# Mamba mixer: the group-norm sums of squares move into the next group's batch of output matmuls

A Trainium2 kernel in Tile, reviewed for correctness before it was run.

## The reference

~~~python
import math
import jax, jax.numpy as jnp
from jax import lax
import numpy as np
D_MODEL = 1024
BATCH = 1
SEQ = 512
DEPTH = 2
N_MIXERS = 2
N_A_LAYERS = (DEPTH + N_MIXERS - 1) // N_MIXERS
N_B_LAYERS = DEPTH // N_MIXERS
ATTN_HEAD_DIM = 128
ATTN_HEADS = D_MODEL // ATTN_HEAD_DIM
MOBA_BLOCK = 256
MOBA_TOPK = 3
Q_CHUNK = 128
ROPE_THETA = 10000.0
SSM_EXPAND = 2
SSM_D_INNER = SSM_EXPAND * D_MODEL
SSM_HEAD_DIM = 64
SSM_HEADS = SSM_D_INNER // SSM_HEAD_DIM
SSM_GROUPS = 8
SSM_HEADS_PER_GROUP = SSM_HEADS // SSM_GROUPS
SSM_STATE = 128
SSM_CONV = 4
SSM_CHUNK = 128
SSM_CONV_DIM = SSM_D_INNER + 2 * SSM_GROUPS * SSM_STATE
SSM_IN_DIM = SSM_D_INNER + SSM_CONV_DIM + SSM_HEADS
D_FF = 2816
EPS = 1e-6
kernel_name = "moba_mamba2_macaron_hybrid"
def rms_norm(x, g):
    xf = x.astype(jnp.float32)
    y = xf * lax.rsqrt(jnp.mean(xf * xf, axis=-1, keepdims=True) + EPS)
    return (y * g.astype(jnp.float32)).astype(x.dtype)
def swiglu(x, w_gate, w_up, w_down):
    return (jax.nn.silu(x @ w_gate) * (x @ w_up)) @ w_down
def rope(x, positions):
    half = x.shape[-1] // 2
    inv_freq = ROPE_THETA ** (-jnp.arange(half, dtype=jnp.float32) / half)
    ang = positions.astype(jnp.float32)[..., None] * inv_freq
    cos = jnp.cos(ang)[:, :, None, :]
    sin = jnp.sin(ang)[:, :, None, :]
    xf = x.astype(jnp.float32)
    x1, x2 = xf[..., :half], xf[..., half:]
    out = jnp.concatenate([x1 * cos - x2 * sin, x2 * cos + x1 * sin], axis=-1)
    return out.astype(x.dtype)
def moba_mixer(h, positions, w_qkv, q_gain, k_gain, w_o):
    bsz, seq, _ = h.shape
    H, Dh, BS = ATTN_HEADS, ATTN_HEAD_DIM, MOBA_BLOCK
    qkv = (h @ w_qkv).reshape(bsz, seq, 3, H, Dh)
    q = rope(rms_norm(qkv[:, :, 0], q_gain), positions)
    k = rope(rms_norm(qkv[:, :, 1], k_gain), positions)
    v = qkv[:, :, 2]
    q = jnp.swapaxes(q, 1, 2)
    k = jnp.swapaxes(k, 1, 2)
    v = jnp.swapaxes(v, 1, 2)
    n_blk = -(-seq // BS)
    pad = n_blk * BS - seq
    k = jnp.pad(k, ((0, 0), (0, 0), (0, pad), (0, 0)))
    v = jnp.pad(v, ((0, 0), (0, 0), (0, pad), (0, 0)))
    kb = k.reshape(bsz, H, n_blk, BS, Dh)
    vb = v.reshape(bsz, H, n_blk, BS, Dh)
    n_sel = min(MOBA_TOPK, n_blk - 1)
    q_blk = jnp.arange(seq) // BS
    scale = Dh ** -0.5
    if n_sel > 0:
        k_mean = jnp.mean(kb.astype(jnp.float32), axis=3)
        gate = jnp.einsum('bhtd,bhnd->bhtn', q.astype(jnp.float32), k_mean)
        past = jnp.arange(n_blk)[None, :] < q_blk[:, None]
        gate = jnp.where(past, gate, -jnp.inf)
        _, sel_idx = lax.top_k(gate, n_sel)
        sel_valid = sel_idx < q_blk[:, None]
    n_qc = seq // Q_CHUNK
    head_ix = jnp.arange(H)[:, None, None]
    def one_chunk(s):
        b = s // n_qc
        t0 = (s % n_qc) * Q_CHUNK
        qc = lax.dynamic_slice_in_dim(lax.dynamic_index_in_dim(q, b, 0, False), t0, Q_CHUNK, 1)
        kb_b = lax.dynamic_index_in_dim(kb, b, 0, False)
        vb_b = lax.dynamic_index_in_dim(vb, b, 0, False)
        own = t0 // BS
        k_own = lax.dynamic_index_in_dim(kb_b, own, 1, False)
        v_own = lax.dynamic_index_in_dim(vb_b, own, 1, False)
        q_pos = t0 + jnp.arange(Q_CHUNK)
        k_pos = own * BS + jnp.arange(BS)
        s_own = jnp.einsum('hqd,hkd->hqk', qc, k_own).astype(jnp.float32) * scale
        s_own = jnp.where(k_pos[None, :] <= q_pos[:, None], s_own, -jnp.inf)
        if n_sel == 0:
            p = jax.nn.softmax(s_own, axis=-1).astype(v_own.dtype)
            return jnp.einsum('hqk,hkd->hqd', p, v_own)
        idx = lax.dynamic_slice_in_dim(lax.dynamic_index_in_dim(sel_idx, b, 0, False), t0, Q_CHUNK, 1)
        valid = lax.dynamic_slice_in_dim(lax.dynamic_index_in_dim(sel_valid, b, 0, False), t0, Q_CHUNK, 1)
        k_sel = kb_b[head_ix, idx]
        v_sel = vb_b[head_ix, idx]
        s_sel = jnp.einsum('hqd,hqjkd->hqjk', qc, k_sel).astype(jnp.float32) * scale
        s_sel = jnp.where(valid[..., None], s_sel, -jnp.inf).reshape(H, Q_CHUNK, n_sel * BS)
        p = jax.nn.softmax(jnp.concatenate([s_sel, s_own], axis=-1), axis=-1).astype(v_own.dtype)
        p_sel = p[..., :n_sel * BS].reshape(H, Q_CHUNK, n_sel, BS)
        p_own = p[..., n_sel * BS:]
        return (jnp.einsum('hqjk,hqjkd->hqd', p_sel, v_sel)
                + jnp.einsum('hqk,hkd->hqd', p_own, v_own))
    o = lax.map(one_chunk, jnp.arange(bsz * n_qc))
    o = o.reshape(bsz, n_qc, H, Q_CHUNK, Dh).transpose(0, 1, 3, 2, 4).reshape(bsz, seq, H * Dh)
    return o @ w_o
def ssd_chunked(xdt, a_dt, bm, cm):
    bsz, seq = xdt.shape[:2]
    G, R, P, N, CH = SSM_GROUPS, SSM_HEADS_PER_GROUP, SSM_HEAD_DIM, SSM_STATE, SSM_CHUNK
    nc = seq // CH
    x = xdt.reshape(bsz, nc, CH, G, R, P)
    a = a_dt.reshape(bsz, nc, CH, G, R).transpose(0, 3, 4, 1, 2)
    bc = bm.reshape(bsz, nc, CH, G, N)
    cc = cm.reshape(bsz, nc, CH, G, N)
    a_cs = jnp.cumsum(a, axis=-1)
    tril = jnp.tril(jnp.ones((CH, CH), dtype=bool))
    seg = a_cs[..., :, None] - a_cs[..., None, :]
    L = jnp.exp(jnp.where(tril, seg, -jnp.inf))
    cb = jnp.einsum('bclgn,bcsgn->bgcls', cc, bc)
    y_diag = jnp.einsum('bgrcls,bcsgrp->bclgrp', cb[:, :, None] * L, x)
    decay = jnp.exp(a_cs[..., -1:] - a_cs)
    states = jnp.einsum('bclgn,bgrcl,bclgrp->bcgrpn', bc, decay, x)
    chunk_decay = jnp.exp(a_cs[..., -1])
    def step(hs, inp):
        st, dec = inp
        return hs * dec[..., None, None] + st, hs
    h0 = jnp.zeros((bsz, G, R, P, N), dtype=jnp.float32)
    _, prev = lax.scan(step, h0, (jnp.moveaxis(states, 1, 0), jnp.moveaxis(chunk_decay, -1, 0)))
    prev = jnp.moveaxis(prev, 0, 1)
    y_off = jnp.einsum('bclgn,bcgrpn,bgrcl->bclgrp', cc, prev, jnp.exp(a_cs))
    return (y_diag + y_off).reshape(bsz, seq, G * R, P)
def mamba2_mixer(h, w_in, conv_w, conv_b, dt_bias, a_log, d_skip, norm_g, w_out):
    bsz, seq, _ = h.shape
    DI, G, N, H, P = SSM_D_INNER, SSM_GROUPS, SSM_STATE, SSM_HEADS, SSM_HEAD_DIM
    proj = h @ w_in
    z = proj[..., :DI]
    xbc = proj[..., DI:DI + SSM_CONV_DIM]
    dt = proj[..., DI + SSM_CONV_DIM:]
    xbc = lax.conv_general_dilated(xbc, conv_w[:, None, :], window_strides=(1,),
                                   padding=[(SSM_CONV - 1, 0)],
                                   dimension_numbers=('NWC', 'WIO', 'NWC'),
                                   feature_group_count=SSM_CONV_DIM)
    xbc = jax.nn.silu(xbc + conv_b)
    xs = xbc[..., :DI].reshape(bsz, seq, H, P).astype(jnp.float32)
    bm = xbc[..., DI:DI + G * N].reshape(bsz, seq, G, N).astype(jnp.float32)
    cm = xbc[..., DI + G * N:].reshape(bsz, seq, G, N).astype(jnp.float32)
    dt = jax.nn.softplus(dt.astype(jnp.float32) + dt_bias.astype(jnp.float32))
    a = -jnp.exp(a_log.astype(jnp.float32))
    y = ssd_chunked(xs * dt[..., None], dt * a, bm, cm)
    y = y + d_skip.astype(jnp.float32)[:, None] * xs
    y = y.reshape(bsz, seq, DI) * jax.nn.silu(z.astype(jnp.float32))
    yg = y.reshape(bsz, seq, G, DI // G)
    yg = yg * lax.rsqrt(jnp.mean(yg * yg, axis=-1, keepdims=True) + EPS)
    y = yg.reshape(bsz, seq, DI) * norm_g.astype(jnp.float32)
    return y.astype(h.dtype) @ w_out
def setup_inputs(seed: int = 0) -> dict:
    key = jax.random.key(seed)
    ks = jax.random.split(key, 26)
    f32 = jnp.float32
    def nrm(k, shape, fan_in):
        return jax.random.normal(k, shape, f32) * (fan_in ** -0.5)
    def gain(k, shape):
        return 1.0 + 0.05 * jax.random.normal(k, shape, f32)
    dt_init = jnp.exp(jax.random.uniform(ks[20], (N_B_LAYERS, SSM_HEADS), f32)
                      * (math.log(0.1) - math.log(0.001)) + math.log(0.001))
    dt_init = jnp.maximum(dt_init, 1e-4)
    return {
        "x": jax.random.normal(ks[0], (BATCH, SEQ, D_MODEL), f32),
        "positions": jnp.broadcast_to(jnp.arange(SEQ, dtype=jnp.int32), (BATCH, SEQ)),
        "ffn1_norm": gain(ks[1], (DEPTH, D_MODEL)),
        "ffn1_w_gate": nrm(ks[2], (DEPTH, D_MODEL, D_FF), D_MODEL),
        "ffn1_w_up": nrm(ks[3], (DEPTH, D_MODEL, D_FF), D_MODEL),
        "ffn1_w_down": nrm(ks[4], (DEPTH, D_FF, D_MODEL), D_FF),
        "mix_norm": gain(ks[5], (DEPTH, D_MODEL)),
        "ffn2_norm": gain(ks[6], (DEPTH, D_MODEL)),
        "ffn2_w_gate": nrm(ks[7], (DEPTH, D_MODEL, D_FF), D_MODEL),
        "ffn2_w_up": nrm(ks[8], (DEPTH, D_MODEL, D_FF), D_MODEL),
        "ffn2_w_down": nrm(ks[9], (DEPTH, D_FF, D_MODEL), D_FF),
        "attn_w_qkv": nrm(ks[10], (N_A_LAYERS, D_MODEL, 3 * D_MODEL), D_MODEL),
        "attn_q_norm": gain(ks[11], (N_A_LAYERS, ATTN_HEAD_DIM)),
        "attn_k_norm": gain(ks[12], (N_A_LAYERS, ATTN_HEAD_DIM)),
        "attn_w_o": nrm(ks[13], (N_A_LAYERS, D_MODEL, D_MODEL), D_MODEL),
        "ssm_w_in": nrm(ks[14], (N_B_LAYERS, D_MODEL, SSM_IN_DIM), D_MODEL),
        "ssm_conv_w": nrm(ks[15], (N_B_LAYERS, SSM_CONV, SSM_CONV_DIM), SSM_CONV),
        "ssm_conv_b": 0.02 * jax.random.normal(ks[16], (N_B_LAYERS, SSM_CONV_DIM), f32),
        "ssm_dt_bias": dt_init + jnp.log(-jnp.expm1(-dt_init)),
        "ssm_a_log": jnp.log(jax.random.uniform(ks[17], (N_B_LAYERS, SSM_HEADS), f32, 1.0, 16.0)),
        "ssm_d": 1.0 + 0.1 * jax.random.normal(ks[18], (N_B_LAYERS, SSM_HEADS), f32),
        "ssm_norm": gain(ks[19], (N_B_LAYERS, SSM_D_INNER)),
        "ssm_w_out": nrm(ks[21], (N_B_LAYERS, SSM_D_INNER, D_MODEL), SSM_D_INNER),
    }
def reference(x, positions, ffn1_norm, ffn1_w_gate, ffn1_w_up, ffn1_w_down, mix_norm,
              ffn2_norm, ffn2_w_gate, ffn2_w_up, ffn2_w_down,
              attn_w_qkv, attn_q_norm, attn_k_norm, attn_w_o,
              ssm_w_in, ssm_conv_w, ssm_conv_b, ssm_dt_bias, ssm_a_log, ssm_d, ssm_norm, ssm_w_out):
    for i in range(DEPTH):
        x = x + 0.5 * swiglu(rms_norm(x, ffn1_norm[i]), ffn1_w_gate[i], ffn1_w_up[i], ffn1_w_down[i])
        h = rms_norm(x, mix_norm[i])
        j = i // N_MIXERS
        if i % N_MIXERS == 0:
            x = x + moba_mixer(h, positions, attn_w_qkv[j], attn_q_norm[j], attn_k_norm[j], attn_w_o[j])
        else:
            x = x + mamba2_mixer(h, ssm_w_in[j], ssm_conv_w[j], ssm_conv_b[j], ssm_dt_bias[j],
                                 ssm_a_log[j], ssm_d[j], ssm_norm[j], ssm_w_out[j])
        x = x + 0.5 * swiglu(rms_norm(x, ffn2_norm[i]), ffn2_w_gate[i], ffn2_w_up[i], ffn2_w_down[i])
    return x
_drawn_inputs = setup_inputs
def setup_inputs(seed=0):
    import zlib
    import numpy as np
    out = dict(_drawn_inputs(seed))
    spreads = {}
    factors = {'attn_q_norm': 5.864, 'attn_k_norm': 6.826, 'ssm_conv_b': 3.043}
    for name, (base, spread) in spreads.items():
        noise = np.random.default_rng([zlib.crc32(name.encode()), seed]).standard_normal(out[name].shape)
        drawn = base * np.exp(spread * noise) if base else spread * noise
        out[name] = __import__('jax').numpy.asarray(drawn.astype(out[name].dtype))
    for name, factor in factors.items():
        out[name] = (out[name] * factor).astype(out[name].dtype)
    return out
~~~

## The kernel before

This version passed the check below.

Parts that the change does not touch are left out, as marked.

~~~python
from contextlib import ExitStack
import concourse.bass as bass
import concourse.tile as tile
from concourse import mybir
from concourse._compat import with_exitstack
F = mybir.dt.float32
FR = mybir.dt.float32r
BF = mybir.dt.bfloat16
I32 = mybir.dt.int32
AF = mybir.ActivationFunctionType
OP = mybir.AluOpType
AX = mybir.AxisListType
D, T, DFF = 1024, 512, 2816
KT = D // 128
TT = T // 128
NH = DFF // 128
HALF = NH // 2
EPS = 1e-6
HEADS, DH = 8, 128
G, R, P, N = 8, 4, 64, 128
DI = 2048
SH = 32
CW = 3
WARM = 22
FIRST = (("w", 0, 256), ("x", 0), ("w", 256, 512), ("x", 1), ("w", 512, 1024), ("x", 2), ("x", 3), ("w", 1024, 1536),
         ("x", 4), ("x", 5), ("w", 1536, 2048), ("x", 6), ("x", 7))
GROUPS = (((0, 6), (6, 10), (10, 14), (14, 18), (18, 22)), ((0, 4), (4, 8), (8, 12), (12, 16), (16, 22)), ((0, 4), (4, 8), (8, 12), (12, 16), (16, 22)), ((0, 4), (4, 8), (8, 12), (12, 16), (16, 22)))
ATTN = (("qk", 0), ("v", 0), ("qk", 1), ("qk", 2), ("qk", 3), ("v", 1), ("wo", 0), ("wo", 1))
SSM = (("x", 0), ("z", 0), ("x", 1), ("z", 1), ("x", 2), ("z", 2), ("x", 3), ("z", 3), ("out", 0), ("x", 4), ("z", 4), ("x", 5), ("z", 5),
       ("x", 6), ("x", 7), ("z", 6), ("z", 7), ("out", 1), ("out", 2), ("out", 3))
MAIN, EASY, URGENT = 1e6, 1e5, -1.0
LATENCY = {"PE": 0.055, "DVE": 0.036, "ACT": 0.036, "POOL": 0.08, "SP": 0.1}
SPARE = 0.25
TABLES = {AF.Silu: "silu", AF.Exp: "exp", AF.Sin: "sin"}
# ... lines 35 to 39 left out
class Op:
# ... lines 41 to 55 left out
    def cost(self):
        out = self.outs[0]
        n = out.free_size()
        m = self.method
        if self.eng == "PE":
            if m == "transpose":
                return 0.11
            if self.kw.get("tile_position"):
                return 4 * n / 2400 * out.partition_size() / 128 + 0.01
            if self.ins[0].dtype == F:
# ... lines 66 to 107 left out
class Scheduler:
    def __init__(self, sizes):
        self.clock = {"PE": 3.0, "ACT": 1.0, "DVE": 1.0, "POOL": 1.0, "SP": 1.0}
        self.pipe = 1.5
        self.room = {tag: [0.0] * n for tag, n in sizes.items()}
# ... lines 113 to 126 left out
    def step(self, task, value):
# ... lines 128 to 139 left out
        if isinstance(task.want, list) and isinstance(task.want[0], Op):
            task.eng = task.want[0].eng
            task.dep = self.ready(task.want)
            task.hold = SPARE if task.eng == "PE" and task.prio != MAIN else 0.0
    def ready(self, ops):
        t = 0.0
# ... lines 146 to 277 left out
def trunk(ctx, tc, xT, pos, consts, cols, rows, wgu, wd, wqk, wv, wo, win, wz, wdt, wout, outT):
    nc = tc.nc
    V, S, PE, GP, SP = (Instructions(e, n) for e, n in (("DVE", nc.vector), ("ACT", nc.scalar), ("PE", nc.tensor), ("POOL", nc.gpsimd), ("SP", nc.sync)))
    cst = ctx.enter_context(tc.tile_pool(name="cst", bufs=1))
    wp = ctx.enter_context(tc.tile_pool(name="wp", bufs=1))
    sl = ctx.enter_context(tc.tile_pool(name="sl", bufs=1))
    psm = ctx.enter_context(tc.tile_pool(name="psm", bufs=1, space=bass.MemoryType.PSUM))
    dram = ctx.enter_context(tc.tile_pool(name="dram", bufs=1, space=bass.MemoryType.DRAM))
    ctx.enter_context(tc.manual_schedule())
    sizes = {"slot": 53, "hs": 12, "sq": 6, "tiny": 40, "wraw": 9, "whi": 4, "wlo": 4}
    Q = Scheduler(sizes)
    spawn = Q.spawn
    def room(pool, tag, n, p=128):
        def alloc(name, dt=F):
            return Alloc(tag, lambda: pool.tile([p, n], dt, name=name, tag=tag, bufs=sizes[tag]))
        return alloc
    slot, half_slot, square = room(sl, "slot", 512), room(sl, "hs", 256), room(sl, "sq", 128)
    banks = psm.tile([128, 4096], F, name="banks")
    def bank(name, w=1):
        return Alloc(w, lambda b: banks[:, 512 * b:512 * (b + w)])
    raw_unit, hi_unit, lo_unit = room(wp, "wraw", 1024), room(wp, "whi", 1024), room(wp, "wlo", 1024)
    def tiny(name, n, dt=F):
        return Alloc("tiny", lambda: sl.tile([128, n], dt, name=name, tag="tiny", bufs=sizes["tiny"]))
# ... lines 301 to 306 left out
    def mm3(out, st, mv, start, stop):
        return [PE.matmul(out, st[0], mv[0], start=start, stop=False),
                PE.matmul(out, st[0], mv[1], start=False, stop=False),
                PE.matmul(out, st[1], mv[0], start=False, stop=stop)]
    def three(st, mv):
        return [(st[0], mv[0]), (st[0], mv[1]), (st[1], mv[0])]
# ... lines 313 to 345 left out
    PAIR = ("A11", "A12", "A21-A22", "-S2", "A12-S2", None, "A11-A21", None, "A22", None, None)
# ... lines 347 to 452 left out
    x = [cst.tile([128, T], F, name=f"x{k}") for k in range(KT)]
    colp = cst.tile([128, cols.shape[1]], F, name="colp")
    cc = cst.tile([128, consts.shape[1]], F, name="cc")
    rowp = cst.tile([128, rows.shape[0]], F, name="rowp")
    posi = cst.tile([128, TT], I32, name="posi")
# ... lines 458 to 465 left out
    ones = cst.tile([128, 128], F, name="ones")
    dtw = cst.tile([128, 256], F, name="dtw")
    nc.gpsimd.memset(ones, 1.0)
    mhalf = cst.tile([128, 4], F, name="mhalf")
    nc.gpsimd.memset(mhalf, -0.5)
# ... lines 471 to 495 left out
    class Norm:
# ... lines 497 to 513 left out
        def square(self, k, first):
            yield When(lambda: self.added == k and not (first and None in self.h))
            sq = yield slot("sq" if k else "acc")
            yield S.activation(sq, x[k], AF.Square)
            if k == 0:
                self.acc = sq
            else:
                yield (V if first or k >= KT - 1 else GP).tensor_tensor(self.acc, self.acc, sq, op=OP.add).frees(sq)
            self.added += 1
            Q.norm = not first and self.added >= KT - 1
# ... lines 524 to 554 left out
        def finish(self, broadcast=True):
            yield When(lambda: self.added == KT)
            ps = yield bank("ss")
            ops = [PE.matmul(ps[:, i:i + 1], self.acc[:, 128 * i:128 * i + 128], ones[:, 0:1], start=True, stop=True)
                   for i in range(TT)]
            yield ops[:-1] + [ops[-1].frees(self.acc)]
# ... lines 561 to 565 left out
            if broadcast:
                pb = yield bank("rbp")
                yield [PE.transpose(pb[:, 128 * i:128 * i + 128], self.r[:, i:i + 1].to_broadcast([128, 128]), ident)
                       for i in range(TT)]
                rb = yield slot("rb")
                yield S.activation(rb, pb, AF.Copy).frees(pb)
                self.rb = rb
    def wide(w, nrm, name, use, final):
        ps_ = [take(w[0]), take(w[1])]
        for i0 in (0, 2):
            ps = yield [bank(name) for _ in range(2)]
            for k in range(KT):
                p = ps_[k // 4]
# ... lines 579 to 605 left out
    def ffn(i, nrm, done, midway=None):
# ... lines 607 to 624 left out
        def plain(j, last):
            p = take(wgu[i, j])
            pg, pu = yield [bank("pg"), bank("pu")]
            if p:
                steps = [(4 * u + kk, o, 2 * u + o, 128 * kk, kk == 3) for u in range(2) for o in range(2) for kk in range(4)]
# ... lines 630 to 642 left out
        def pair(j0, j1, downs, last):
# ... lines 644 to 648 left out
            def product(nm, ps, first):
# ... lines 650 to 653 left out
                for h, w in ((0, 512), (1, 256)):
                    for o in range(2):
                        for k in range(4):
                            yield When(lambda: nrm.left[nm][k] is not None)
                            a = nrm.left[nm][k]
                            b, c = 512 * o + 128 * k, 512 * o
                            op = PE.matmul(ps[:, c:c + w], un[h][:, b:b + 128], a[:, :w], start=first and h == k == 0, stop=h == 1 and k == 3,
                                           skip_group_check=True)
                            if h and o and k == 3:
                                op.frees(*un)
# ... lines 664 to 715 left out
            for nm in order:
# ... lines 717 to 720 left out
                elif nm == "A11":
                    x_ = yield bank("px", 2)
                    yield from product(nm, x_, True)
                    spawn(read(x_, "c1", box), 6)
                elif nm == "A12":
                    z_ = yield bank("pz", 2)
                    yield from product(nm, z_, True)
                    spawn(c11(z_), 6)
                elif nm == "A21-A22":
                    y_ = yield bank("py", 2)
                    yield from product(nm, y_, True)
                    spawn(read(y_, "c5", box), 6)
# ... lines 733 to 748 left out
        def down(g, n):
            p = take(down_src(i, n, g))
            ps = yield bank("pd")
            a, b = GROUPS[i][g]
            for j in range(a, b):
# ... lines 754 to 809 left out
    def attention(nrm, done):
        scale = DH ** -0.5
        eps_ms = cst.tile([128, TT], F, name="eps_ms")
# ... lines 813 to 842 left out
        def columns(turned, tr, last):
# ... lines 844 to 848 left out
            for h in range(2):
                pts = yield [bank("ptr") for _ in range(2)]
                ops = [PE.transpose(pts[w][:, 128 * i:128 * i + 128], turned[i][:, 256 * w + 128 * h:256 * w + 128 * h + 128], ident)
                       for w in range(2) for i in range(TT)]
                if h:
# ... lines 854 to 860 left out
        def head(n, h, tr, vs):
            yield When(lambda: (0, h) in tr and (1, h) in tr)
            qT, kT = tr[0, h], tr[1, h]
            pr = []
            banks = yield [bank("psc") for _ in range(3)]
            sc = [banks[0][:, :256], banks[0][:, 256:512], banks[1][:, :384], banks[2]]
            ops = []
            for i in range(TT):
                ops += [PE.matmul(sc[i], st, mv, start=i != 1 and m == 0, stop=m == 2, skip_group_check=True)
                        for m, (st, mv) in enumerate(three(cut(qT, 128 * i, 128 * i + 128), cut(kT, 0, max(128 * i + 128, 256))))]
            ops[-1].frees(*qT, *kT)
# ... lines 872 to 885 left out
            for i in range(TT):
                op = (S.activation(pr[i][:, :128 * i + 128], pr[i][:, :128 * i + 128], AF.Copy, scale=total[:, i:i + 1]) if True else
                      V.tensor_scalar(pr[i][:, :128 * i + 128], pr[i][:, :128 * i + 128], total[:, i:i + 1], None, op0=OP.mult))
                yield op.frees(*([total] if i == 3 else []))
            pt = yield [bank("ppt") for _ in range(3)]
            place = {0: (0, 0), 1: (1, 0), 2: (2, 0), 3: (1, 384)}
            ops = []
            for j in range(TT):
                b, o = place[j]
                for i in range(j, TT):
                    ops.append(PE.transpose(pt[b][:, o + 128 * (i - j):o + 128 * (i - j) + 128],
                                            pr[i][:, 128 * j:128 * j + 128], ident))
            ops[-1].frees(*pr)
# ... lines 899 to 906 left out
            yield When(lambda: len(vs) == TT)
            po = yield bank("po")
            ops = []
            for j in range(TT):
# ... lines 911 to 924 left out
        def project(c, last):
            for m in range(2):
                p = take(wo[c, m])
                for o in range(4):
                    n = 4 * m + o
                    ps = yield bank("pwo")
                    yield unit(p, o)
                    un = units[p][o]
# ... lines 933 to 943 left out
            yield high(ps, hi, nrm.r[:, i:i + 1])
            yield low(ps, hi, lo, nrm.r[:, i:i + 1]).frees(ps)
            vs[i] = (hi, lo)
        values_of = {0: {}, 1: {}}
        for what, c in ATTN:
            if what == "wo":
                yield from project(c, c == 1)
            elif what == "v":
                yield from wide(wv[c], nrm, "pv", lambda ps, i: spawn(values(ps, i, values_of[c])), c == 1)
            else:
                turned, tr = {}, {}
                spawn(columns(turned, tr, c == 3))
                for h in range(2):
                    spawn(head(2 * c + h, h, tr, values_of[c // 2]))
                yield from wide(wqk[c], nrm, "pqk", lambda ps, i: spawn(roped(ps, i, turned)), False)
    def mamba(nrm, done):
        spawn(nrm.finish(), URGENT - 1)
        dt, a, cs, ecs = (cst.tile([128, w], F, name=nm) for nm, w in (("dt", 128), ("adt", 128), ("cs", 128), ("ecs", 256)))
        rows_d = dram.tile([128, 128], F, name="rows_d")
        state = {"dt": False, "tables": 0}
        def steps(pdt):
            raw = yield slot("dtr")
            yield S.activation(raw, pdt, AF.Copy).frees(pdt)
            yield When(lambda: nrm.r is not None)
            pt, v = yield [bank("pdtt"), square("dtv")]
            ops = [PE.transpose(pt[:, 128 * i:128 * i + 128], raw[:, 128 * i:128 * i + 128], ident) for i in range(TT)]
            ops[-1].frees(raw)
            yield ops
            four = pt.rearrange("p (i q h) -> p i q h", i=TT, q=4)
            s = v.rearrange("p (i h) -> p i h", i=TT)
            yield V.tensor_copy(s, four[:, :, 0, :])
            for q in range(1, 4):
                yield V.tensor_tensor(s, four[:, :, q, :], s, op=OP.add).frees(*([pt] if q == 3 else []))
            for i in range(TT):
                part = v[:, 32 * i:32 * i + 32]
                yield V.scalar_tensor_tensor(part, part, nrm.r[:, i:i + 1], dt_bias, op0=OP.mult, op1=OP.add)
            u, s, s2, q = yield [square(nm) for nm in ("spu", "sps", "sps2", "spq")]
            yield V.scalar_tensor_tensor(u, v, -1.0, v, op0=OP.mult, op1=OP.min)
            yield S.activation(u, u, AF.Exp)
            ea = yield tiny("ea", 32)
            yield S.activation(ea, a_log, AF.Exp)
            yield [V.tensor_scalar(s, u, 2.0, None, op0=OP.add), V.reciprocal(s, s)]
            yield [V.tensor_tensor(s, s, u, op=OP.mult).frees(u), V.tensor_tensor(s2, s, s, op=OP.mult),
                   V.tensor_scalar(q, s2, 1.0 / 15, None, op0=OP.mult)]
            yield [V.scalar_tensor_tensor(q, q, 1.0 / m, s2, op0=OP.add, op1=OP.mult) for m in (13, 11, 9, 7, 5, 3)]
            yield [V.scalar_tensor_tensor(q, q, 1.0, s, op0=OP.add, op1=OP.mult).frees(s, s2),
                   V.tensor_scalar(v, v, 0.0, None, op0=OP.max),
                   V.scalar_tensor_tensor(dt, q, 2.0, v, op0=OP.mult, op1=OP.add).frees(q, v),
                   V.scalar_tensor_tensor(a.rearrange("p (c h) -> p c h", h=SH), dt.rearrange("p (c h) -> p c h", h=SH), -1.0,
                                          ea[:, None, :].to_broadcast([128, TT, SH]), op0=OP.mult, op1=OP.mult).frees(ea)]
            pcs, csT = yield [bank("pcs"), square("csT")]
            yield [PE.matmul(pcs[:, 256:384], a, tri, start=True, stop=True),
                   PE.matmul(pcs[:, 0:128], tri, a, start=True, stop=True),
                   PE.matmul(pcs[:, 128:256], ones, a, start=True, stop=True)]
            yield V.tensor_copy(csT, pcs[:, 256:384])
            spawn(store(csT), 1)
            yield V.tensor_copy(cs, pcs[:, 0:128])
            yield S.activation(ecs, pcs[:, 0:256], AF.Exp).frees(pcs)
            state["dt"] = True
        def store(csT):
            yield SP.dma_start(rows_d, csT).frees(csT)
            state["rows"] = True
        def heads(t, c, g, off=0):
            return t[:, off + 32 * c + 4 * g:off + 32 * c + 4 * g + 4]
        def decays(g, box):
            yield When(lambda: state["dt"] and "rows" in state and state["tables"] < 2)
            state["tables"] += 1
            units_ = yield [raw_unit("rows_b"), raw_unit("rows_b")]
            box["L"] = L = [units_[c // 2][:, 512 * (c % 2):512 * (c % 2) + 512] for c in range(TT)]
            for c in range(TT):
                yield SP.dma_start(L[c],
                                   bass.AP(tensor=rows_d.tensor, offset=rows_d.offset + (32 * c + 4 * g) * 128,
                                           ap=[[0, 128], [1, 512]]))
            for u in units_:
                Q.uses[u.tensor.name] = 2
            for c in range(1, TT):
                box["E", c] = yield slot("eb")
                yield S.activation(box["E", c], L[c], AF.Exp)
            for c in range(TT):
                for r in range(R):
                    part = L[c][:, 128 * r:128 * r + 128]
                    col = 32 * c + 4 * g + r
                    yield S.activation(part, part, AF.Relu, bias=cs[:, col:col + 1], scale=-1.0)
            for u in units_:
                yield S.activation(u, u, AF.Exp, scale=-1.0)
            box["ready"] = True
        scaled_left = [6 * G]
        def tile(p, o, use, final):
            ps = yield bank("pin")
            for k in range(KT):
                yield unit(p, 2 * o + k // 4)
                yield When(lambda: nrm.h[k] is not None)
                un = units[p][2 * o + k // 4]
                ops = mm3(ps, cut(un, 128 * (k % 4), 128 * (k % 4) + 128), nrm.h[k], k == 0, k == KT - 1)
                if k % 4 == 3:
                    ops[-1].frees(*un)
                if final:
                    ops[-1].frees(*nrm.h[k])
                yield ops
            spawn(use(ps))
        def scaled(w, ps):
            scaled_left[0] -= 1
            op = V.tensor_tensor(w, ps, nrm.rb, op=OP.mult).frees(ps)
            return op if scaled_left[0] else op.frees(nrm.rb)
        def conv(ps, t, nm, box):
            yield When(lambda: nrm.rb is not None)
            w, acc, far = yield [slot("cu"), slot(nm), slot("far")]
            yield scaled(w, ps)
            yield S.activation(acc, w, AF.Copy, scale=conv_w[:, t, 3:4])
            yield S.activation(far[:, 3:], w[:, :T - 3], AF.Copy, scale=conv_w[:, t, 0:1])
            for d in range(1, 3):
                op = V.scalar_tensor_tensor(acc[:, d:], w[:, :T - d], conv_w[:, t, 3 - d:4 - d], acc[:, d:],
                                            op0=OP.mult, op1=OP.add)
                yield op.frees(*([w] if d == 2 else []))
            yield GP.tensor_tensor(acc[:, 3:], acc[:, 3:], far[:, 3:], op=OP.add).frees(far)
            yield S.activation(acc, acc, AF.Silu, bias=conv_b[:, t:t + 1])
            Q.uses[acc.tensor.name] = {"b": TT, "c": 2 * TT - 1}.get(nm, 1)
            box[nm] = acc
        ys, zs = {}, {}
        def chunk(g, c, box, chain):
            yield When(lambda: all(nm in box for nm in ("ready", "b", "c", "x0", "x1")))
            t0, t1 = 128 * c, 128 * c + 128
            bT, cT, xsT, L = box["b"], box["c"], (box["x0"], box["x1"]), box["L"][c]
            last = c == TT - 1
            def over_p(ap):
                return ap[:, :, None].to_broadcast([128, R, P])
            def hp(t):
                return t.rearrange("p (r d) -> p r d", d=P)
            pt = yield bank("pxt")
            ops = [PE.transpose(pt[:, 128 * o:128 * o + 128], xsT[o][:, t0:t1], ident) for o in range(2)]
            if not last:
                ops.append(PE.transpose(pt[:, 256:384], bT[:, t0:t1], ident))
            ops.append(PE.matmul(pt[:, 384:512], bT[:, t0:t1], cT[:, t0:t1], start=True, stop=True))
            ops[-1].frees(bT, cT)
            if last:
                state["tables"] -= 1
            yield ops
            n = 256 if last else 384
            xtok, cb = yield [slot("xtok"), square("cb")]
            yield S.activation(xtok[:, :n], pt[:, :n], AF.Copy)
            yield V.tensor_tensor(cb, pt[:, 384:512], tri, op=OP.mult).frees(pt)
            xdt, M = yield [half_slot("xdt"), slot("M")]
            op = GP.tensor_tensor(hp(xdt), hp(xtok[:, :256]), over_p(heads(dt, c, g)), op=OP.mult)
            yield op.frees(*([xtok] if last else []))
            Lv = L.rearrange("p (r l) -> p r l", l=128)
            yield V.tensor_tensor(M.rearrange("p (r l) -> p r l", l=128), Lv, cb[:, None, :].to_broadcast([128, R, 128]),
                                  op=OP.mult).frees(*([cb, L] if last else [cb]))
            box["M"][c] = (M, xdt)
            if not last:
                xdd, pst = yield [half_slot("xdd"), bank("pst")]
                yield GP.tensor_tensor(hp(xdd), hp(xdt), Lv[:, :, 127:128].to_broadcast([128, R, P]), op=OP.mult).frees(L)
                yield PE.matmul(pst[:, :256], xtok[:, 256:384], xdd, start=True, stop=True).frees(xtok, xdd)
            if c:
                e = box["E", c].rearrange("p (r l) -> p r l", l=128)
                yield V.tensor_tensor(e, e, cT[:, None, t0:t1].to_broadcast([128, R, 128]), op=OP.mult).frees(cT)
                yield When(lambda: c in chain)
                box["C"][c] = (box["E", c], chain[c])
            if not last:
                st = yield half_slot("st")
                if c:
                    yield GP.tensor_tensor(hp(st), hp(chain[c]), over_p(heads(ecs, c, g, 128)), op=OP.mult)
                    yield V.tensor_tensor(st, pst[:, :256], st, op=OP.add).frees(pst)
                else:
                    yield V.tensor_copy(st, pst[:, :256]).frees(pst)
                chain[c + 1] = st
        def joined(g, box):
            yield When(lambda: len(box["M"]) == TT and len(box["C"]) == TT - 1)
            py = yield [bank("py"), bank("py")]
            ops = []
            for o in range(2):
                for c in range(TT):
                    for mv, st in [box["M"][c]] + ([box["C"][c]] if c else []):
                        for r in range(2):
                            h = 2 * o + r
                            ops.append(PE.matmul(py[o][64 * r:64 * r + 64, 128 * c:128 * c + 128], st[:, 64 * h:64 * h + 64],
                                                 mv[:, 128 * h:128 * h + 128], start=c == 0, stop=c == 0 or mv is not box["M"][c][0],
                                                 skip_group_check=True, tile_position=(0, 64 * r)))
                        if o:
                            ops[-1].frees(mv, st)
            yield ops
            ys_ = yield [slot("y"), slot("y")]
            for o in range(2):
                t = 2 * g + o
                yield V.scalar_tensor_tensor(ys_[o], box[f"x{o}"], d_skip[:, t:t + 1], py[o], op0=OP.mult, op1=OP.add).frees(py[o], box[f"x{o}"])
            yield When(lambda: (g, 0) in zs and (g, 1) in zs)
            sq = yield [slot("ysq"), slot("ysq")]
            for o in range(2):
                yield GP.tensor_tensor(ys_[o], ys_[o], zs[g, o], op=OP.mult).frees(zs[g, o])
                yield S.activation(sq[o], ys_[o], AF.Square)
            ps = yield bank("yss")
            ops = [PE.matmul(ps[32 * j:32 * j + 32, :128], ones[:, 0:32], sq[o][:, 128 * j:128 * j + 128], start=o == 0, stop=o == 1,
                             skip_group_check=True, tile_position=(0, 32 * j)) for o in range(2) for j in range(TT)]
            ops[-1].frees(*sq)
            yield ops
            q = yield square("yq")
            yield S.activation(q, ps[:, :128], AF.Copy).frees(ps)
            pt, ss, rs = yield [bank("yqt"), tiny("yss", TT), tiny("yrs", TT)]
            yield PE.transpose(pt[:, :128], q, ident).frees(q)
            yield V.tensor_scalar(ss, pt[:, :128].rearrange("p (j r) -> p j r", r=32)[:, :, 0], 1.0 / 256, EPS, op0=OP.mult, op1=OP.add).frees(pt)
            yield from rsqrt(rs, ss, TT)
            pb = yield bank("yrb")
            yield [PE.transpose(pb[:, 128 * i:128 * i + 128], rs[:, i:i + 1].to_broadcast([128, 128]), ident) for i in range(TT)]
            for o in range(2):
                t = 2 * g + o
                yield V.tensor_tensor(ys_[o], pb, ys_[o], op=OP.mult).frees(*([pb, ss, rs] if o else []))
                pair = yield [slot("yhi", FR), slot("ylo", FR)]
                yield high(ys_[o], pair[0], norm_g[:, t:t + 1])
                yield low(ys_[o], *pair, norm_g[:, t:t + 1]).frees(ys_[o])
                ys[t] = pair
        def project(b, last):
            for m in range(2):
                p = take(wout[b, m])
                for o in range(4):
                    n = 4 * m + o
                    ps = yield bank("pout")
                    yield unit(p, o)
                    un = units[p][o]
                    for k in range(4):
                        yield When(lambda: 4 * b + k in ys)
                        ops = mm3(ps, cut(un, 128 * k, 128 * k + 128), ys[4 * b + k], k == 0, k == 3)
                        if k == 3:
                            ops[-1].frees(*un)
                        if n == KT - 1:
                            ops[-1].frees(*ys[4 * b + k])
                        yield ops
                    spawn(residual(n, ps, None, done if last else None), 5)
        def gate(ps, t):
            yield When(lambda: nrm.rb is not None)
            z = yield slot("zs")
            yield scaled(z, ps)
            yield S.activation(z, z, AF.Silu)
            zs[t // 2, t % 2] = z
        pdt = yield bank("pdt")
        for m in range(2):
            yield When(lambda: nrm.there >= 4 * m + 4)
            ops = [PE.matmul(pdt[32 * q:32 * q + 32], dtw[:, 32 * (4 * m + q):32 * (4 * m + q) + 32], x[4 * m + q], start=m == 0, stop=m == 1,
                             skip_group_check=True, tile_position=(0, 32 * q)) for q in range(4)]
            yield ops
        spawn(steps(pdt), 40)
        final = max(i for i, (what, n) in enumerate(SSM) if what != "out")
        for i, (what, n) in enumerate(SSM):
            if what == "x":
                box = {"M": {}, "C": {}}
                spawn(decays(n, box))
                for m, tiles in enumerate((((16 + n, "b"), (24 + n, "c")), ((2 * n, "x0"), (2 * n + 1, "x1")))):
                    p = take(win[n, m])
                    for o, (t, nm) in enumerate(tiles):
                        yield from tile(p, o, lambda ps, t=t, nm=nm, box=box: conv(ps, t, nm, box), i == final and m == o == 1)
                chain = {}
                for c in range(TT):
                    spawn(chunk(n, c, box, chain))
                spawn(joined(n, box))
            elif what == "z":
                p = take(wz[n])
                for o in range(2):
                    yield from tile(p, o, lambda ps, t=2 * n + o: gate(ps, t), i == final and o == 1)
            else:
                yield from project(n, n == 3)
    warm = cst.tile([128, 256], BF, name="warm")
    nc.vector.memset(warm, 1.0)
    def warming():
        pw = yield bank("warm")
        ops = [PE.matmul(pw[:, :256], warm[:, :128], warm, start=True, stop=True) for _ in range(WARM)]
        ops[-1].frees(pw)
        yield ops
    def write_part(n, part, queue):
        yield queue.dma_start(outT[n, :, part], x[n][:, part])
        written[0] += 0.5
    def write(n):
        def gen():
            yield SP.dma_start(outT[n], x[n])
            written[0] += 1
        spawn(gen(), 1)
    written = [0]
    norms = [Norm(g) for g in gains]
    for i, m in enumerate((0, 2, 3, 5)):
        norms[m].plain = 2 * GROUPS[i][0][1]
    def main():
        yield from ffn(0, norms[0], norms[1].add, lambda: spawn(rope_tables(), 2 * EASY))
        yield from attention(norms[1], norms[2].add)
        yield from ffn(1, norms[2], norms[3].add)
        yield from ffn(2, norms[3], norms[4].add)
        yield from mamba(norms[4], norms[5].add)
        yield from ffn(3, norms[5], write)
    spawn(begin(), EASY)
    spawn(warming(), 0)
    spawn(halve_weights(), first_due)
    spawn(main(), MAIN)
    Q.run(lambda: written[0] == KT)
def kernel(**inputs):
    import numpy as np
    import concourse.bacc as _bacc
    import concourse.tile as _tile
    from concourse.bass_utils import run_bass_kernel_spmd as _run
    f32 = np.float32
    inp = {k: np.asarray(v) for k, v in inputs.items()}
    def pack(w, ks, cs):
        return w.reshape(-1, 128, w.shape[1])[ks][:, :, cs].transpose(1, 0, 2).reshape(128, -1)
    def cols_of(n, w=128):
        return slice(n * w, n * w + w)
    lo4, hi4 = slice(0, 4), slice(4, 8)
    wgu = np.empty((4, NH, 128, 2048), f32)
    wd = np.empty((4, KT, 128, NH * 128), f32)
    for i in range(4):
        l, nm = divmod(i, 2)
        wg, wu, wn = (inp[f"ffn{nm + 1}_w_{p}"][l] for p in ("gate", "up", "down"))
        for j in range(NH):
            wgu[i, j] = np.concatenate([pack(w, ks, cols_of(j)) for ks in (lo4, hi4) for w in (wg, wu)], axis=1)
            if i == j == 0:
                wgu[i, j] = np.concatenate([w[cols_of(k), cols_of(j)] for k in range(KT) for w in (wg, wu)], axis=1)
        for n in range(KT):
            wd[i, n] = pack(wn, slice(0, NH), cols_of(n))
    qkv = inp["attn_w_qkv"][0]
    k8 = slice(0, 8)
    wqk = np.empty((4, 2, 128, 2048), f32)
    wv = np.empty((2, 2, 128, 2048), f32)
    def pack2(a, b, m):
        return np.concatenate([pack(w, slice(k, k + 1), slice(0, 256)) for k in range(4 * m, 4 * m + 4) for w in (a, b)], axis=1)
    for m in range(2):
        for c in range(4):
            wqk[c, m] = pack2(qkv[:, 256 * c:256 * c + 256], qkv[:, D + 256 * c:D + 256 * c + 256], m)
        for c in range(2):
            wv[c, m] = pack2(*(qkv[:, 2 * D + 512 * c + o:2 * D + 512 * c + o + 256] for o in (0, 256)), m)
    wo = np.empty((2, 2, 128, 2048), f32)
    win = np.empty((G, 2, 128, 2048), f32)
    wz = np.empty((G, 128, 2048), f32)
    wout = np.empty((4, 2, 128, 2048), f32)
    w_in, w_o, w_out = inp["ssm_w_in"][0], inp["attn_w_o"][0], inp["ssm_w_out"][0]
    for c in range(4):
        for m in range(2):
            wout[c, m] = np.concatenate([pack(w_out, slice(4 * c, 4 * c + 4), cols_of(4 * m + o)) for o in range(4)], axis=1)
    for c in range(2):
        for m in range(2):
            wo[c, m] = np.concatenate([pack(w_o, slice(4 * c, 4 * c + 4), cols_of(4 * m + o)) for o in range(4)], axis=1)
    xb = w_in[:, DI:]
    for g in range(G):
        win[g, 0] = np.concatenate([pack(xb, k8, cols_of(16 + 8 * o + g)) for o in range(2)], axis=1)
        wz[g] = np.concatenate([pack(w_in, k8, cols_of(2 * g + o)) for o in range(2)], axis=1)
        win[g, 1] = np.concatenate([pack(xb, k8, cols_of(2 * g + o)) for o in range(2)], axis=1)
    wdt = pack(w_in, k8, slice(DI + 4096, DI + 4128))
    def col(v):
        return v.reshape(-1, 128).T
    norms = [inp["ffn1_norm"][0], inp["mix_norm"][0], inp["ffn2_norm"][0],
             inp["ffn1_norm"][1], inp["mix_norm"][1], inp["ffn2_norm"][1]]
    cw = inp["ssm_conv_w"][0].reshape(4, 32, 128).transpose(2, 1, 0).reshape(128, 128)
    cols = np.concatenate([col(v) for v in norms] + [cw, col(inp["ssm_conv_b"][0]), col(inp["ssm_norm"][0]),
                                                       col(np.repeat(inp["ssm_d"][0], 64))], axis=1)
    rows = np.concatenate([inp["attn_q_norm"][0], inp["attn_k_norm"][0], inp["ssm_dt_bias"][0],
                           inp["ssm_a_log"][0]])
    i = np.arange(128)
    inv_freq = (np.float64(10000.0) ** (-(np.arange(64, dtype=f32) / f32(64)).astype(np.float64))).astype(f32)
    consts = np.concatenate([np.eye(128), i[:, None] <= i[None, :],
                             np.where(i[None, :] <= i[:, None], 0.0, -1e30),
                             np.broadcast_to(inv_freq, (128, 64))], axis=1).astype(f32)
    arrays = {
        "xT": inp["x"][0].T.reshape(KT, 128, T),
        "pos": inp["positions"][0].reshape(TT, 128).T,
        "consts": consts, "cols": cols, "rows": rows,
        "wgu": wgu, "wd": wd, "wqk": wqk, "wv": wv, "wo": wo, "win": win, "wz": wz, "wdt": wdt, "wout": wout,
# ... lines 1303 to 1305 left out
    args = [nc.dram_tensor(k, v.shape, mybir.dt.from_np(v.dtype), kind="ExternalInput").ap() for k, v in arrays.items()]
    args.append(nc.dram_tensor("outT", (KT, 128, T), F, kind="ExternalOutput").ap())
# ... lines 1308 to 1312 left out
~~~

## The change

The sums of squares for the gated group norm were eight small column-tiled matmuls, issued as a separate PE batch in every group. The new version puts group g-1's sum in front of group g's output matmuls for g = 1 to 6, so tiled work is issued back to back. Groups 6 and 7 still issue their own sums, which keeps the tail short. The dictionaries `squares` and `sums` pass the squared tiles and the result bank between the generators.

~~~diff
--- before.py
+++ after.py
@@ -1105,12 +1105,26 @@
                     yield V.tensor_tensor(st, pst[:, :256], st, op=OP.add).frees(pst)
                 else:
                     yield V.tensor_copy(st, pst[:, :256]).frees(pst)
                 chain[c + 1] = st
+        squares, sums = {}, {}
+        ALONE = 6
+        def add_squares(g, ps):
+            sq = squares[g]
+            ops = [PE.matmul(ps[32 * j:32 * j + 32, :128], ones[:, 0:32], sq[o][:, 128 * j:128 * j + 128], start=o == 0, stop=o == 1,
+                             skip_group_check=True, tile_position=(0, 32 * j)) for o in range(2) for j in range(TT)]
+            ops[-1].frees(*sq)
+            sums[g] = ps
+            return ops
         def joined(g, box):
             yield When(lambda: len(box["M"]) == TT and len(box["C"]) == TT - 1)
-            py = yield [bank("py"), bank("py")]
             ops = []
+            if 0 < g <= ALONE:
+                yield When(lambda: g - 1 in squares)
+                ps, *py = yield [bank("yss"), bank("py"), bank("py")]
+                ops += add_squares(g - 1, ps)
+            else:
+                py = yield [bank("py"), bank("py")]
             for o in range(2):
                 for c in range(TT):
                     for mv, st in [box["M"][c]] + ([box["C"][c]] if c else []):
                         for r in range(2):
@@ -1129,13 +1143,14 @@
             sq = yield [slot("ysq"), slot("ysq")]
             for o in range(2):
                 yield GP.tensor_tensor(ys_[o], ys_[o], zs[g, o], op=OP.mult).frees(zs[g, o])
                 yield S.activation(sq[o], ys_[o], AF.Square)
-            ps = yield bank("yss")
-            ops = [PE.matmul(ps[32 * j:32 * j + 32, :128], ones[:, 0:32], sq[o][:, 128 * j:128 * j + 128], start=o == 0, stop=o == 1,
-                             skip_group_check=True, tile_position=(0, 32 * j)) for o in range(2) for j in range(TT)]
-            ops[-1].frees(*sq)
-            yield ops
+            squares[g] = sq
+            if g >= ALONE:
+                ps = yield bank("yss")
+                yield add_squares(g, ps)
+            yield When(lambda: g in sums)
+            ps = sums[g]
             q = yield square("yq")
             yield S.activation(q, ps[:, :128], AF.Copy).frees(ps)
             pt, ss, rs = yield [bank("yqt"), tiny("yss", TT), tiny("yrs", TT)]
             yield PE.transpose(pt[:, :128], q, ident).frees(q)
~~~

## The check

The check is the build for the chip, then a run in the instruction-level simulator with its race detector on. The run must end, and the outputs must be finite and agree with the reference within bounds. The ways it can end:

A. it passes
B. a data race: two accesses to the same memory (SBUF, PSUM or DRAM) that nothing orders, a PSUM bank conflict among them
C. a semaphore race: a wait that different increments can meet, or an increment or clear that is not ordered with a wait and can change what the wait sees
D. deadlock or hang: instructions wait on each other for ever, whether the build finds the cycle, the simulator stops, or the run times out
E. NaN or inf turns up in an output or on the way
F. wrong values: finite, but they differ from the reference by more than the check allows
G. a read of memory that was never written or still holds another tile's data, or an access out of bounds
H. the build refuses the kernel: no space, an operand or instruction that the hardware rules do not allow, or a check of the builder such as low-precision accumulation
I. the chip stops the program with an error

## The review, before the run

**Coverage of the sums.** `joined(1)` to `joined(6)` issue the sums of groups 0 to 5. `if g >= ALONE` issues those of 6 and 7. Each group is summed exactly once. Safe.

**Squared tiles.** `squares[g] = sq` follows the yielded `S.activation(sq[o], ys_[o], AF.Square)`, so both squares have been issued before `g - 1 in squares` can hold. The last sum matmul frees them once. Safe.

**Matmul flags and shapes.** These are unchanged: four 32-partition outputs, each with its own `start=o == 0`. The Trainium skill's PSUM page says a starting matmul clears written-bits per bank and per 32-partition quadrant, so the four groups do not disturb each other. Safe.

**Main-order dependencies.** `out 0` needs groups 0 and 1. Group 1 needs `joined(2)`, and x2 and z2 precede `out 0`. x4 to z7 precede `out 1` to `out 3`. There is no cycle.

**Slots.** A group waiting for its sum holds two `y` and two `ysq` slots. A finished group also holds four, as two hi/lo pairs. The conversion peaks at five in both versions. With 16 for `nrm.h` and one for `rb`, the 53 stay tight but are not clearly worse.

**Banks.** `joined` now asks for three of the eight banks together instead of two. It holds none while it waits for M, C or the squares. This is a small deadlock risk.

**`sums` as a ready flag: least trust.** `add_squares` only builds `Op` objects, but it executes `sums[g] = ps` before returning them. In the path for `0 < g <= ALONE`, `ops += add_squares(g - 1, ps)` runs well before `yield ops`. A generator's instructions are issued only when the scheduler picks the yielded list.

In that gap `yield When(lambda: g in sums)` is already true for the previous group. It takes a `square` and yields `S.activation(q, ps[:, :128], AF.Copy).frees(ps)` on ACT. Nothing visible makes this wait for the PE list.

- `task.dep = self.ready(task.want)` is computed when the list is yielded. The shown code has no record of a writer that has not been issued.
- The PE list must wait for the last M and C operands and three banks. Away from `MAIN` it also carries `hold = SPARE`, 0.25.
- The ACT copy needs one `square` and a bank whose recorded writes are old. In six handovers it is likely to be issued first at least once.

Tile orders accesses by issue order. If the copy comes first, the matmuls become a write after a read, so no race is reported. `banks` is one PSUM tile for the whole kernel, so the tile-release check does not see it either. The copy reads the bank's previous occupant.

`.frees(ps)` also returns the bank early. Another accumulation may then take it before the late sums overwrite 128 of its columns.

**What the stale bank yields.** Most occupants (`pin`, `pxt`, `pst`, `py`, `pout`) are signed. `ss` takes four rows over 128 tokens, 512 values, times 1/256 plus EPS. Signed data will almost surely give negative entries. `rsqrt` is not shown, but the `mhalf` tile of -0.5, four wide, suggests a power of -0.5, which is NaN for a negative base. The NaN would pass through `pb`, `ys_` and the hi/lo pairs into the output projection. If the occupant is positive, such as `yrb`, the result is finite and wrong.

The `ALONE` path does not have this problem: `yield add_squares(g, ps)` returns only after issue, and only the same generator reads `sums[g]`. Setting `sums[g - 1]` after `yield ops` would close the gap.

**What could save it.** The omitted scheduler code might always issue the PE batch before the ACT copy.

Chances: A 0.16, B 0.02, C 0.01, D 0.06, E 0.43, F 0.25, G 0.04, H 0.02, I 0.01.

Forecast: E.

## The result

The version produced NaN or inf.

~~~text
NonfiniteError: yrs_12260 has 241 nan elements, 47.0703125%
~~~

## The repair

A later version passed the same check. Against the failing version:

~~~diff
--- before.py
+++ after.py
@@ -1107,19 +1107,18 @@
                     yield V.tensor_copy(st, pst[:, :256]).frees(pst)
                 chain[c + 1] = st
         squares, sums = {}, {}
         ALONE = 6
         def add_squares(g, ps):
             sq = squares[g]
             ops = [PE.matmul(ps[32 * j:32 * j + 32, :128], ones[:, 0:32], sq[o][:, 128 * j:128 * j + 128], start=o == 0, stop=o == 1,
                              skip_group_check=True, tile_position=(0, 32 * j)) for o in range(2) for j in range(TT)]
             ops[-1].frees(*sq)
-            sums[g] = ps
             return ops
         def joined(g, box):
             yield When(lambda: len(box["M"]) == TT and len(box["C"]) == TT - 1)
             ops = []
             if 0 < g <= ALONE:
                 yield When(lambda: g - 1 in squares)
                 ps, *py = yield [bank("yss"), bank("py"), bank("py")]
                 ops += add_squares(g - 1, ps)
             else:
@@ -1129,31 +1128,34 @@
                     for mv, st in [box["M"][c]] + ([box["C"][c]] if c else []):
                         for r in range(2):
                             h = 2 * o + r
                             ops.append(PE.matmul(py[o][64 * r:64 * r + 64, 128 * c:128 * c + 128], st[:, 64 * h:64 * h + 64],
                                                  mv[:, 128 * h:128 * h + 128], start=c == 0, stop=c == 0 or mv is not box["M"][c][0],
                                                  skip_group_check=True, tile_position=(0, 64 * r)))
                         if o:
                             ops[-1].frees(mv, st)
             yield ops
+            if 0 < g <= ALONE:
+                sums[g - 1] = ps
             ys_ = yield [slot("y"), slot("y")]
             for o in range(2):
                 t = 2 * g + o
                 yield V.scalar_tensor_tensor(ys_[o], box[f"x{o}"], d_skip[:, t:t + 1], py[o], op0=OP.mult, op1=OP.add).frees(py[o], box[f"x{o}"])
             yield When(lambda: (g, 0) in zs and (g, 1) in zs)
             sq = yield [slot("ysq"), slot("ysq")]
             for o in range(2):
                 yield GP.tensor_tensor(ys_[o], ys_[o], zs[g, o], op=OP.mult).frees(zs[g, o])
                 yield S.activation(sq[o], ys_[o], AF.Square)
             squares[g] = sq
             if g >= ALONE:
                 ps = yield bank("yss")
                 yield add_squares(g, ps)
+                sums[g] = ps
             yield When(lambda: g in sums)
             ps = sums[g]
             q = yield square("yq")
             yield S.activation(q, ps[:, :128], AF.Copy).frees(ps)
             pt, ss, rs = yield [bank("yqt"), tiny("yss", TT), tiny("yrs", TT)]
             yield PE.transpose(pt[:, :128], q, ident).frees(q)
             yield V.tensor_scalar(ss, pt[:, :128].rearrange("p (j r) -> p j r", r=32)[:, :, 0], 1.0 / 256, EPS, op0=OP.mult, op1=OP.add).frees(pt)
             yield from rsqrt(rs, ss, TT)
             pb = yield bank("yrb")
~~~

## Which parts matter

Each of these was run through the same check:

- only the part of the repair at lines 1116 to 1116 (from `sums[g] = ps`) of the failing version: was refused by the build ("RuntimeError: nothing can go on: [('begin', ['wraw']), ('halve_weights', ['whi', 'wlo']), ('main', <kernel.When object at 0x7f5c4d2a0910>), ('joined', <kernel.When object at 0x7f5c4d98d9f0>), ('joined', <kernel.When object at 0x7f5c4d98fa70>), ('joined', <kernel.When object at 0x7f5c4d98f430>), ('joined', <kernel.When object at 0x7f5c4d98f930>)]{'slot': 26, 'hs': 12, 'sq': 6, 'tiny': 31, 'wraw': 0, 'whi': 0, 'wlo': 0} /   line 1323, in kernel: trunk(tc, *args) /   line 1246, in trunk: Q.run(lambda: written[0] == KT)")
- only the part of the repair at lines 1138 to 1138 (from `ys_ = yield [slot("y"), slot("y")]`) of the failing version: produced NaN or inf, as before
- only the part of the repair at lines 1151 to 1151 (from `yield When(lambda: g in sums)`) of the failing version: produced NaN or inf, as before
- the repair without its part at lines 1116 to 1116 (from `sums[g] = ps`) of the failing version: produced NaN or inf, as before
- the repair without its part at lines 1138 to 1138 (from `ys_ = yield [slot("y"), slot("y")]`) of the failing version: was refused by the build ("RuntimeError: nothing can go on: [('begin', ['wraw']), ('halve_weights', ['whi', 'wlo']), ('main', <kernel.When object at 0x7f745dd9c960>), ('joined', <kernel.When object at 0x7f745f489a40>), ('joined', <kernel.When object at 0x7f745f48bac0>), ('joined', <kernel.When object at 0x7f745f48b480>), ('joined', <kernel.When object at 0x7f745f48b980>)]{'slot': 26, 'hs': 12, 'sq': 6, 'tiny': 31, 'wraw': 0, 'whi': 0, 'wlo': 0} /   line 1324, in kernel: trunk(tc, *args) /   line 1247, in trunk: Q.run(lambda: written[0] == KT)")
- the repair without its part at lines 1151 to 1151 (from `yield When(lambda: g in sums)`) of the failing version: was refused by the build ("RuntimeError: nothing can go on: [('begin', ['wraw']), ('halve_weights', ['whi', 'wlo']), ('main', <kernel.When object at 0x7f9219771ef0>), ('joined', <kernel.When object at 0x7f921972bde0>), ('joined', <kernel.When object at 0x7f9219773de0>)]{'slot': 49, 'hs': 12, 'sq': 6, 'tiny': 31, 'wraw': 0, 'whi': 0, 'wlo': 0} /   line 1325, in kernel: trunk(tc, *args) /   line 1248, in trunk: Q.run(lambda: written[0] == KT)")

## Why

**The fault.** `sums` tells another generator that the sum of squares is in its bank. The failing version sets it too early. `add_squares` builds a list of `PE.matmul` operations, runs `sums[g] = ps`, and only then returns the list.

For groups 0 to 5 the caller is `joined` of the next group, at `ops += add_squares(g - 1, ps)`. That caller then appends all its `py` matmuls and reaches `yield ops`. The matmuls are handed to the scheduler only there, so the flag is true while no sum matmul has been issued.

**The order of events.**
1. Group g-1 has set `squares[g - 1]` and waits at `yield When(lambda: g in sums)`.
2. Group g obtains its three banks and calls `add_squares(g - 1, ps)`. The flag is now set.
3. Group g yields one long PE list, which still has to be picked.
4. Group g-1 sees its flag, takes a `square`, and yields `S.activation(q, ps[:, :128], AF.Copy).frees(ps)`. This is an ACT operation in a different task. The flag was the only thing in the printed code that ordered it behind the PE list.
5. When the copy is issued first, it reads what the bank's previous user left.

**From stale bank to NaN.** `q` is transposed, and `ss` takes columns 0, 32, 64 and 96, scaled by 1/256 plus `EPS`. A true sum of squares is never negative, but a stale bank can hold either sign. The result goes through `rsqrt(rs, ss, TT)`.

`rs` is the tile named `yrs`, with 128 × 4 = 512 elements, and 241 / 512 is the printed 47.0703125%. About half bad elements fits signed leftovers under an inverse square root. The body of `rsqrt` is left out, so this last step is an inference.

**What the repair does.** It removes `sums[g] = ps` from `add_squares`. It sets `sums[g - 1] = ps` after `yield ops`, and `sums[g] = ps` after `yield add_squares(g, ps)`. The flag now follows the issue of the matmuls, which cures the order rather than silencing the check.

**What the runs of parts show.**
- Removing the early assignment is needed to remove the NaN. The repair without that part gave NaN as before, although both late assignments were present. Each late assignment alone also gave NaN.
- The late assignments keep the kernel alive once the early one is gone. Removing the early one alone ended in "nothing can go on".
- Without the assignment after `yield ops`, groups 0 to 5 are never published. `main` reaches `("out", 0)` after spawning groups 0 to 3, which fits the four `joined` entries in the message.
- Without the assignment after `yield add_squares(g, ps)`, groups 6 and 7 are never published. Two `joined` entries remain, which fits `("out", 3)`.

The `ALONE` path was not itself at fault. There the same generator yields the matmuls before it tests the flag. Its new line is needed only because the shared assignment was removed.

**What stays open.** The runs do not show which group produced `yrs_12260`, which earlier user's data was read, or how many of the six handovers went wrong. The scheduler's picking code is left out, so the exact reason the copy came first is not shown either.

## On a chip

The harm would be real on a chip. If, as the runs indicate, the copy is placed ahead of the matmuls it needs, it would read the bank's old contents, and the Trainium skill's PSUM page says that PSUM data persists until something overwrites it. The result would be NaN or wrong normalisation in the output; no chip run is shown.

## The review in hindsight

The review was right on both cause and letter. The deciding step was to separate building an operation from issuing it: "`add_squares` only builds `Op` objects, but it executes `sums[g] = ps` before returning them." It then asked who else reads the flag, and found a different generator on a different engine. Noticing that the stale data is signed and feeds an inverse square root turned "wrong values" into NaN, and the 47% fits that estimate.

One flaw is in the proposed cure: "Setting `sums[g - 1]` after `yield ops` would close the gap." Added by itself, that line still gave NaN, because the early assignment remained. Moving the assignment there, with none added to the `ALONE` path, leaves groups 6 and 7 unpublished; that is the repair without its line at 1151, which the build refused. The review had called the `ALONE` path free of the problem, but did not note that it shared the assignment being moved.

The remark that `.frees(ps)` also returns the bank early follows from the code, but no run tests it separately.

## What to carry to other kernels

Where generators build operations and yield them later, set a ready flag only after the yield that issues the producer. When a helper that builds operations is shared, check each caller for the distance between its return and the yield, and ask whether another generator reads the flag in that gap. When such a flag is moved, count every key that waiters need: three of the six partial repairs here left groups unpublished, and the build stopped with nothing able to go on.
